# A change to a kernel

A Trainium2 kernel in raw Bass. Each change is traced through the code before it is run; then its result is given, and at the end why.

## The inputs

From the reference program:

~~~python
D_MODEL = 1024
BATCH = 1
SEQ = 256
DEPTH = 2
HEAD_DIM = 64
ROPE_THETA = 10000.0
NORM_EPS = 1e-6
NEG = -1e30
BRANCH_W = D_MODEL // 2
N_BRANCH = 4
NSA_HEADS = BRANCH_W // HEAD_DIM
NSA_KV = 2
NSA_R = NSA_HEADS // NSA_KV
CMP_LEN = 32
CMP_STRIDE = 16
CMP_HIDDEN = 256
SEL_LEN = 64
SEL_TOPK = 16
NSA_WINDOW = 512
SEL_Q_CHUNK = 32
FORCE_BONUS = 1e3
SWA_HEADS = BRANCH_W // HEAD_DIM
SWA_KV = 2
SWA_R = SWA_HEADS // SWA_KV
SWA_WINDOW = 128
Q_BLOCK = 128
CONV_CH = BRANCH_W
CONV_WIDTH = 31
POOL_CH = BRANCH_W
POOL_WINDOWS = (2, 4, 8, 16)
POOL_GROUPS = 4
POOL_GROUP_CH = POOL_CH // POOL_GROUPS
D_FF = ((8 * D_MODEL // 3) + 127) // 128 * 128
FFN_CONV_WIDTH = 3
IN_SIZES = (
    NSA_HEADS * HEAD_DIM,
    3 * 2 * NSA_KV * HEAD_DIM,
    3 * NSA_HEADS,
    SWA_HEADS * HEAD_DIM,
    2 * SWA_KV * HEAD_DIM,
    2 * CONV_CH,
    POOL_CH,
)
IN_COLS = sum(IN_SIZES)
DEPTH_2 = 1
CTX_LEN = 256
GRID_W = 64
SSD_HEADS = 16
SSD_HEAD_DIM = 64
SSD_GROUPS = 2
OFF_Z = 0
def setup_inputs(seed=0):
    out = dict(first_inputs(seed))
    for name, value in second_inputs(seed + 1).items():
        if name != "x":
            out[name + "_2"] = value
    return out
def setup_inputs(seed=0):
    import zlib
    import numpy as np
    out = dict(_drawn_inputs(seed))
    spreads = {}
    factors = {'swa_sinks': 4.641,
     'conv_b': 4.104,
     'conv_ln_b': 8.0,
     'ffn_conv_b': 4.75,
     'ctx_2': 8.0,
     'c_ctx_2': 7.734,
     'b_mod_2': 7.028,
     'conv_b_2': 8.0,
     'a_log_2': 3.998,
     'd_skip_2': 64.0,
     'ssd_norm_g_2': 28.351,
     'q_norm_g_2': 8.0,
     'k_norm_g_2': 8.0,
     'ln1_b_2': 2.768,
     'b_rg_2': 37.259,
     'b_re_2': 64.0,
     'ln2_b_2': 2.76}
    for name, (base, spread) in spreads.items():
        noise = np.random.default_rng([zlib.crc32(name.encode()), seed]).standard_normal(out[name].shape)
        drawn = base * np.exp(spread * noise) if base else spread * noise
        out[name] = jnp.asarray(drawn.astype(out[name].dtype))
    for name, factor in factors.items():
        out[name] = (out[name] * factor).astype(out[name].dtype)
    return out
~~~

## The kernel

This version passes the check below. Parts that the changes do not touch are left out, as marked.

~~~python
from contextlib import ExitStack
import numpy as np
import concourse.bass as bass
import concourse.mybir as mybir
F32 = mybir.dt.float32
F32R = mybir.dt.float32r
ALU = mybir.AluOpType
ACT = mybir.ActivationFunctionType
AX_X = mybir.AxisListType.X
P = 128
T = 256
TT = T // P
D = 1024
KD = D // P
LAYERS = 2
DH = 64
# ... lines 17 to 19 left out
SLOTS = 4
CH = 2048
DFF = 2816
FB = DFF // P
TAPS = 31
CMP_N = 15
N_LAYER_CHUNKS = 92
SPLITS = 3
FFN_CHUNKS = FB + FB // 2
MODS = 6 * KD
MOD_STEPS = MODS // (4 * LAYERS)
# ... lines 31 to 40 left out
])
ROWS, N_ROWS = offsets([("mix_post", D), ("ffn_post", D), ("sinks", 8)])
# ... lines 43 to 49 stand in the diff
    def put(name, value):
        at, width = CONST[name]
        c[:, at:at + width] = np.asarray(value, np.float32).reshape(P, width)
# ... lines 53 to 71 left out
    put("axial", np.stack([np.cos(ang), np.sin(ang), -np.sin(ang)], 1))
    put("pool_inv", np.broadcast_to(
# ... lines 74 to 79 stand in the diff
    def __init__(self, psum, filled, drained, region=REGION, ring=4):
        self.psum, self.filled, self.drained, self.region, self.ring = psum, filled, drained, region, ring
        self.jobs, self.turn, self.sum, self.next = {}, {}, {}, 0
    def plan(self, name, region=None, drains=1):
        if region is None:
            region, self.next = f"a{self.next % self.ring}", self.next + 1
        before, turn = self.sum.get(region, 0), self.turn.get(region, 0)
        self.jobs[name] = (region, turn + 1, before, before + drains)
        self.turn[region], self.sum[region] = turn + 1, before + drains
    def out(self, name):
        at, width = self.region[self.jobs[name][0]]
        return self.psum[:, at:at + width]
    def claim(self, pe, name):
        region, _, before, _ = self.jobs[name]
        if before:
            pe.wait_ge(self.drained[region], before)
    def fill(self, ins, name):
        ins.then_inc(self.filled[self.jobs[name][0]], 1)
    def wait_filled(self, eng, name):
        region, turn, _, _ = self.jobs[name]
        eng.wait_ge(self.filled[region], turn)
    def drain(self, ins, name):
        ins.then_inc(self.drained[self.jobs[name][0]], 1)
    def wait_drained(self, eng, name):
        region, _, _, after = self.jobs[name]
# ... lines 105 to 113 left out
            eng.wait_ge(self.sem, self.n - less)
def bc(ap, shape):
# ... lines 116 to 127 stand in the diff
        for t in range(TT):
            jobs.plan(("ht", c, t))
# ... lines 130 to 143 left out
    for kv in range(2):
        jobs.plan(("hid", kv))
    jobs.plan(("bg", 0))
    for kv in range(2):
# ... lines 148 to 160 left out
    for a, t, g in ITEMS:
        jobs.plan(("S", a, t, g), "s")
        for kb in range(t + 1):
            jobs.plan(("PT", a, t, g, kb), "t")
        if g == 1 and a >= 1:
# ... lines 166 to 171 stand in the diff
        for i in range(4):
            if (n, i) == (3, 2):
                for t in range(TT):
                    jobs.plan(("obT", t), drains=4)
            jobs.plan(("up", n, i))
# ... lines 177 to 195 stand in the diff
    drained = {r: sems(f"drained_{r}") for r in REGION}
    jobs = Jobs(psum, filled, drained)
# ... lines 198 to 203 left out
    flat_ready = sems("flat_ready")
# ... lines 205 to 222 left out
    f_part = sems("f_part")
    ffn_init = sems("ffn_init")
    gelued = sems("gelued")
    f_ready = sems("f_ready")
    x_ready = sems("x_ready")
    params = sems("params")
# ... lines 229 to 239 stand in the diff
    sc, pt = mem["sc"], mem["pt"]
# ... lines 241 to 243 left out
    hsum = pt_flat[:, 1024:1024 + 2 * T].rearrange("p (v t) -> p v t", v=2)
# ... lines 245 to 247 left out
    mixT, bglu, cpad, acc, tmp, mixS, split2 = (mem[k] for k in ("hT", "bglu", "cpad", "acc", "tmp", "mixS", "split2"))
    brS = {n: mem["brS"][:, :, i, :, :] for i, n in enumerate((0, 2, 3))}
    brS[1] = mem["br1"]
    cols, rows, const = mem["cols"], mem["rows"], mem["const"]
    def K(name, a=0, b=None):
        at, width = CONST[name]
        return const[:, at + a:at + (width if b is None else b)]
# ... lines 255 to 260 left out
    ident = K("ident")
# ... lines 262 to 270 left out
    sinkv = small[:, 192:200].rearrange("p (b j) -> p b j", b=2)
# ... lines 272 to 279 stand in the diff
        return first_ffn + n - n_up, split[:, (n - n_up) % SPLITS, :, :], SPLITS
    def split_hi(act, n):
        c, slot, turns = split_slot(n)
        if turns <= n < n_up or n >= n_up + turns:
            act.wait_ge(used[(c - turns) % SLOTS], l * (N_LAYER_CHUNKS // SLOTS) + ((c - turns) // SLOTS + 1))
        act.wait_ge(landed[c % SLOTS], (l * (N_LAYER_CHUNKS // SLOTS) + (c // SLOTS + 1)) * 16)
        act.activation(slot[:, 0, :], ring[:, c % SLOTS, :], ACT.Copy).then_inc(hi_ready, 1)
    def split_lo(dve, n):
        c, slot, _ = split_slot(n)
        dve.wait_ge(hi_ready, n + 1)
        dve.tensor_tensor(slot[:, 1, :], ring[:, c % SLOTS, :], slot[:, 0, :].bitcast(F32), ALU.subtract).then_inc(lo_ready, 1)
    with nc.Block() as block:
# ... lines 292 to 298 left out
        def _(pe):
            state = {"chunk": 0, "owed": None}
            def next_chunk():
                c = state["chunk"]
                state["chunk"] += 1
                pe.wait_ge(landed[c % SLOTS], (l * (N_LAYER_CHUNKS // SLOTS) + (c // SLOTS + 1)) * 16)
                return ring[:, c % SLOTS, :]
            def done_with(ins):
                ins.then_inc(used[(state["chunk"] - 1) % SLOTS], 1)
            def carry(ins):
                if state["owed"] is not None:
                    ins.then_inc(used[state["owed"]], 1)
                    state["owed"] = None
            def release(name):
                assert state["owed"] is None
                state["owed"] = (state["chunk"] - 1) % SLOTS
            def transpose4(name, blocks):
                jobs.claim(pe, name)
                out = jobs.out(name)
                for i, b in enumerate(blocks):
                    n = b.shape[1]
                    mm = pe.transpose(out[0:n, i * P:(i + 1) * P], b, ident)
# ... lines 321 to 347 stand in the diff
                jobs.fill(mm, ("modT", i))
            def mods(steps):
                for i in steps:
                    mod(i)
                    if i - 1 in steps:
                        mod_turn(i - 1)
# ... lines 354 to 360 left out
            for w in ("kv", "kv2", "q", "dq"):
                for half in range(2):
                    chunk = next_chunk().rearrange("p (k n) -> p k n", k=4)
# ... lines 364 to 388 left out
            def blocks_fm(name):
                chunk = next_chunk().rearrange("p (k m) -> p k m", k=KD)
                jobs.claim(pe, name)
                for b in range(2):
                    for k in range(KD):
                        mm = pe.matmul(jobs.out(name)[:, b * T:(b + 1) * T], chunk[:, k, b * P:(b + 1) * P], hT[:, k, :],
                                       start=(k == 0), stop=(k == KD - 1))
                        if k == 0:
                            carry(mm)
                jobs.fill(mm, name)
                return name
# ... lines 400 to 411 left out
            for kv in range(2):
                for half in range(2):
# ... lines 414 to 423 stand in the diff
                        done_with(mm)
                jobs.fill(mm, ("hid", kv))
                release(("hid", kv))
            release(blocks_fm(("bg", 0)))
            for kv in range(2):
# ... lines 429 to 436 stand in the diff
            release(blocks_fm(("bg", 1)))
            jobs.wait_drained(pe, ("hidT", 0))
# ... lines 439 to 444 left out
            jobs.wait_drained(pe, ("hidT", 1))
# ... lines 446 to 463 left out
            for t in range(TT):
# ... lines 465 to 469 left out
                jobs.fill(mm, ("cs", t))
# ... lines 471 to 478 stand in the diff
                    pe.wait_ge(cmp_p, t + 1)
# ... lines 480 to 564 left out
            for c in range(2):
                for half in range(2):
# ... lines 567 to 569 left out
                    for t in range(TT):
# ... lines 571 to 580 left out
                        if half == 1:
                            jobs.fill(mm, name)
                    if half == 0:
# ... lines 584 to 595 stand in the diff
                jobs.claim(pe, ("ffn", j))
                for b in range(2):
# ... lines 598 to 609 left out
            for i in range(FB // 2):
                hi, lo = (part.rearrange("p (k n) -> p k n", k=2) for part in next_split(n_up + FB + i))
                for k in range(2):
                    n = 2 * i + k
                    pe.wait_ge(f_ready, n + 1)
                    for t in range(TT):
                        for c in range(2):
# ... lines 617 to 622 left out
                            if n == FB - 1:
                                jobs.fill(mm, name)
# ... lines 625 to 633 stand in the diff
        @block.scalar
        def _(act):
            order = Signal(a_order)
            def square(src, out, total, sig):
                act.activation(out, src, ACT.Square, accum_out=total).then_inc(sig, 1)
# ... lines 639 to 643 left out
            def copy_out(name, dst, src=None, scale=1.0, func=ACT.Copy):
                jobs.wait_filled(act, name)
                jobs.drain(act.activation(dst, jobs.out(name) if src is None else src, func, scale=scale), name)
            def mods_out(steps):
# ... lines 648 to 654 stand in the diff
                    copy_out((w, t), proj[:, t, at:at + 512])
            copy_out("ga", small[:, 0:48], jobs.out("ga")[:, 0:48], func=ACT.Sigmoid)
# ... lines 657 to 660 left out
            for t in range(TT):
                copy_out(("qT", t), qTs[:, 0, :, t * P:(t + 1) * P], jobs.out(("qT", t)).rearrange("p (m t) -> p m t", m=4), 0.125)
# ... lines 663 to 669 stand in the diff
                copy_out(("rqT", t), qTs[:, 1, :, t * P:(t + 1) * P], jobs.out(("rqT", t)).rearrange("p (m t) -> p m t", m=4), 0.125)
                copy_out(("rdT", t), qTs[:, 2, :, t * P:(t + 1) * P], jobs.out(("rdT", t)).rearrange("p (m t) -> p m t", m=4), 0.125)
            for i in range(2):
                jobs.wait_filled(act, ("pool", i))
                for b in range(2):
                    n = 2 * i + b
                    jobs.drain(act.activation(brS[2][:, 0, n, :], jobs.out(("pool", i))[:, b * T:(b + 1) * T], ACT.Copy,
                                              scale=C("pool_s", n, n + 1)), ("pool", i))
            gate_at = {"n": 0}
            def gate_out(n):
                for _ in range(n):
# ... lines 681 to 686 stand in the diff
                act.wait_ge(masked, i + 1)
# ... lines 688 to 749 left out
            def post(kind, c, t):
                name = (kind, c, t)
                jobs.wait_filled(act, name)
                jobs.drain(act.activation(tm[:, t, c * 512:(c + 1) * 512], jobs.out(name), ACT.Copy), name)
                region, _, before, _ = jobs.jobs[name]
                act.wait_ge(drained[region], before + 1)
                jobs.drain(act.activation(jobs.out(name), jobs.out(name), ACT.Square, accum_out=ss4[:, t, c:c + 1]), name)
# ... lines 757 to 763 stand in the diff
                square(x[:, t, :], tm[:, t, :], ss[:, t:t + 1], squares)
            split_hi(act, n_up + 1)
# ... lines 766 to 770 left out
            for j in range(FB + 1):
# ... lines 772 to 780 left out
                if j >= 1:
                    u = hq[(j - 1) % 2][:, ((j - 1) // 2 % 2) * 512:((j - 1) // 2 % 2) * 512 + 512]
                    jobs.wait_drained(act, ("ffn", j - 1))
                    act.activation(u[:, 0:T], u[:, 0:T], ACT.Gelu_apprx_tanh).then_inc(gelued, 1)
                if j < FB:
                    split_hi(act, n_up + j + SPLITS)
            for n in range(FB + SPLITS, FFN_CHUNKS):
                split_hi(act, n_up + n)
# ... lines 789 to 795 stand in the diff
            conv = Signal(conv_done)
# ... lines 797 to 808 left out
            def mods_in(steps):
                for i in steps:
                    name = ("modT", i)
                    at = l * (4 * MOD_STEPS) + 4 * i
                    jobs.wait_filled(dve, name)
                    jobs.drain(dve.tensor_tensor(mem["modT"][:, bass.ds(at, 4), :], jobs.out(name)[:, 0:8].rearrange("p (b v) -> p b v", v=2),
                                                 bc(mem["cond"][:, bass.ds(at + 16, 4)].unsqueeze(2), [P, 4, 2]), ALU.add), name)
# ... lines 816 to 853 left out
            for g in range(4):
                src = cpad[:, g, :]
                for s in range(g + 1):
                    sh = 1 << s
                    lo = 2 * sh - 1
                    dst = bufs[s % 2]
                    order.up(dve.tensor_tensor(dst[:, lo:16 + T], src[:, lo:16 + T], src[:, lo - sh:16 + T - sh], ALU.add))
                    order.here(dve)
                    src = dst
                w = 2 << g
                out = pooled_in[:, g, :]
                order.up(dve.scalar_tensor_tensor(out=out, in0=src[:, 16:16 + T], scalar=1.0 / w, in1=cpad[:, g, 16:16 + T],
                                                  op0=ALU.mult, op1=ALU.subtract))
                order.here(dve)
# ... lines 868 to 883 stand in the diff
                order.up(dve.tensor_tensor(bglu[:, 2 * i:2 * i + 2, TAPS - 1:TAPS - 1 + T], bglu[:, 2 * i:2 * i + 2, TAPS - 1:TAPS - 1 + T],
# ... lines 885 to 978 left out
            def out_low(i):
                a, t, g = ITEMS[i]
                if a > 0 and g == 1:
# ... lines 982 to 984 left out
                    jobs.drain(dve.tensor_tensor(part[:, 1, :, :], jobs.out(("O", a, t)).rearrange("p (m t) -> p m t", m=4),
                                                 part[:, 0, :, :].bitcast(F32), ALU.subtract), ("O", a, t))
            for i in range(len(ITEMS) + 1):
# ... lines 988 to 992 left out
                    weigh(i - 1)
# ... lines 994 to 999 stand in the diff
            for t in range(TT):
# ... lines 1001 to 1004 left out
            for t in range(TT):
                dve.wait_ge(lnstd_ready, t + 1)
                jobs.drain(dve.tensor_scalar(ln_tm[:, t, :], jobs.out(("convT", t)), mv[:, t, 0:1], lnstd[:, t:t + 1],
# ... lines 1008 to 1010 left out
            for bi, n in enumerate(BRANCH_ORDER):
                dve.wait_ge(gates_ready, bi + 1)
                for i in range(4):
# ... lines 1014 to 1016 left out
                    if bi == 0:
                        dst = mixT[:, 2 * i:2 * i + 2, :].rearrange("p b t -> p (b t)")
                    else:
                        if k >= 2:
                            dve.wait_ge(mixed, k - 1)
                        dst = tmp[:, k % 2, :]
                        k += 1
                    jobs.drain(dve.tensor_tensor(dst, jobs.out(name), g2, ALU.mult), name)
                    if i % 2 == 1:
                        chunk = 2 * bi + i // 2
# ... lines 1027 to 1034 left out
            for i in range(4):
                dve.wait_ge(mix_hi, i + 1)
                dve.tensor_tensor(mixS[:, 1, 2 * i:2 * i + 2, :], mixT[:, 2 * i:2 * i + 2, :], mixS[:, 0, 2 * i:2 * i + 2, :].bitcast(F32),
                                  ALU.subtract).then_inc(mix_lo, 1)
            for n in range(9, n_up):
                split_lo(dve, n)
            def residual(kind, g, first):
                for t in range(TT):
# ... lines 1043 to 1045 left out
                    order.up(dve.scalar_tensor_tensor(out=tm[:, t, :], in0=tm[:, t, :], scalar=rstd[:, 2 + t:3 + t], in1=R(g),
                                                      op0=ALU.mult, op1=ALU.mult))
# ... lines 1048 to 1054 stand in the diff
            split_lo(dve, n_up + 1)
            def low_part(n):
# ... lines 1057 to 1059 left out
                dve.tensor_tensor(part[:, 1, :, :], hf32[:, n % 2, :].rearrange("p (m t) -> p m t", m=4), part[:, 0, :, :].bitcast(F32),
                                  ALU.subtract).then_inc(h_lo, 1)
            for n in range(2 * TT + 1):
                if n < 2 * TT:
# ... lines 1064 to 1068 left out
                    jobs.drain(dve.tensor_tensor(hf32[:, n % 2, :].rearrange("p (m t) -> p m t", m=4), jobs.out(name).rearrange("p (m t) -> p m t", m=4),
                                                 bc(C("g_ffn", 4 * c, 4 * c + 4).unsqueeze(2), [P, 4, P]), ALU.mult), name)
                    jobs.wait_drained(dve, name)
                    dve.sem_inc(scaled, 1)
# ... lines 1073 to 1079 stand in the diff
                for step in (1, 2):
                    for b in range(2):
# ... lines 1082 to 1087 left out
                        ins = dve.scalar_tensor_tensor(out=u[:, b * T + step:(b + 1) * T], in0=out[:, b * T:(b + 1) * T - step], scalar=w,
                                                       in1=u[:, b * T + step:(b + 1) * T], op0=ALU.mult, op1=ALU.add)
                        if step == 2 and b == 1:
                            jobs.drain(ins, ("ffn", j))
                        else:
                            order.up(ins)
                split_lo(dve, n_up + j + SPLITS)
# ... lines 1095 to 1101 stand in the diff
            def chain(ins):
                order.up(ins)
                order.here(pool)
            def inv_root(dst, total, n):
                chain(pool.tensor_scalar(msq[:, 0:2], total, 1.0 / n, EPS, ALU.mult, ALU.add))
                pool.tensor_tensor(dst, msq[:, 0:2], K("mhalf", 0, 2), ALU.pow).then_inc(rstd_ready, 1)
            pool.wait_ge(squares, TT)
# ... lines 1109 to 1114 stand in the diff
                    src = cdT[64 * par:64 * par + 64, m, :].rearrange("p (n r) -> p n r", r=16)
                    for half in range(2):
                        s = src[:, half:half + CMP_N, :].rearrange("p n (l r) -> p l n r", r=2)[:, :, :, par]
                        ps = C("pos", 16 * kv + 8 * half, 16 * kv + 8 * half + 8)[64 * par:64 * par + 64, :]
                        ins = pool.tensor_tensor(flat[64 * par:64 * par + 64, kv, 8 * half:8 * half + 8, m % 2, :], s,
                                                 bc(ps.unsqueeze(2), [64, 8, CMP_N]), ALU.add)
                        if half == 1:
                            ins.then_inc(flat_ready, 1)
# ... lines 1123 to 1128 left out
                pool.tensor_tensor(lnstd[:, t:t + 1], msq[:, 2:3], K("mhalf", 0, 1), ALU.pow).then_inc(lnstd_ready, 1)
                pool.wait_ge(lnstd_ready, t + 1)
            k = 0
            for n in BRANCH_ORDER[1:]:
                for i in range(4):
# ... lines 1134 to 1136 left out
                    dst = mixT[:, 2 * i:2 * i + 2, :].rearrange("p b t -> p (b t)")
                    pool.tensor_tensor(dst, dst, tmp[:, k % 2, :], ALU.add).then_inc(mixed, 1)
                    k += 1
            def post(kind, turn):
# ... lines 1141 to 1145 left out
                pool.tensor_tensor(rstd[:, 2:4], msq[:, 0:2], K("mhalf", 0, 2), ALU.pow).then_inc(rstd_ready, 1)
# ... lines 1147 to 1150 left out
            for j in range(FB):
                u = hq[j % 2][:, (j // 2 % 2) * 512:(j // 2 % 2) * 512 + 512]
# ... lines 1153 to 1163 stand in the diff
DX = 12
SEQ_TILES = 4
ALPHA = 2.0 ** 0.25
LN_EPS = 1e-5
EXPERTS = 16
EXPERT_STEP = 4
N_BLOCK2_CHUNKS = 2 + 6 + 4 + 4 + 8
COLS2, N_COLS2 = offsets([("conv_w", 5 * DX), ("conv_b", DX), ("ssd_g", 8), ("w_dt", KD * 32), ("w_r", KD * 20)])
ROWS2, N_ROWS2 = offsets([("ln1_g", D), ("ln1_b", D), ("ln2_g", D), ("ln2_b", D), ("dtb", 32), ("alog", 32), ("qn", DH), ("kn", DH),
                          ("br", 20), ("skip", 16)])
MEM2 = dict(z=(TT, 1024), y=(2, 1024), cols2=(N_COLS2,), rows2=(N_ROWS2,), sm=(960,), sm2=(950,), aT=(2, P), combT=(T,))
MEM2_MIX = dict(
    hT=(KD, 512), bcf=(4, 512), xs=(4, 1024), kv=(4, 512), xdt=(4, 1024), wx=(2, 1024), q=(TT, 1024), bt=(4, 256),
    kT=(2, 512), probs=(4, 1024), m=(4, 512), cb=(2, 2, 2, P),
)
MEM2_MOE_SPLIT = dict(split=(SPLITS, 2, CH), hfS=(2, KD, T), hidS=(2, 2, 512))
MEM2_MOE = dict(combB=(EXPERTS, T), pe=(2, 512), hid=(2, 512), hf=(KD, T))
STATES = [(0, 0), (1, 0), (2, 0), (1, 1), (0, 1), (3, 1)]
UNITS = [(t, g, quad) for t in range(TT) for g in range(2) for quad in range(2)]
HEAD_ITEMS = [(t, b, g) for t in range(TT) for b in range(8) for g in range(2)]
def plan_block2(jobs):
# ... lines 1185 to 1200 left out
        for half in range(2):
# ... lines 1202 to 1252 left out
def block2(nc, mem, ring, landed, used, wts, psum, sems, cols_dram, rows_dram, ctx_dram, out_dram):
# ... lines 1254 to 1256 left out
    jobs = Jobs(psum, filled, drained, region, ring=3)
# ... lines 1258 to 1297 left out
    split, hfS, hidS, combB, gated, hid, hf = (mem[k] for k in ("split", "hfS", "hidS", "combB", "pe", "hid", "hf"))
    H = mem["probs"]
    qT = H[:, 0:2, :].rearrange("p a (b t) -> p (a b) t", t=T)
    p, pt = (H[:, i, :].rearrange("p (b k) -> p b k", b=2) for i in (2, 3))
    hT, xdt, bcf, z, q, kv, xs, bt, wx, y, kT, m, cb = (mem[k] for k in (
        "hT", "xdt", "bcf", "z", "q", "kv", "xs", "bt", "wx", "y", "kT", "m", "cb"))
    x, const, cols, rows, sm = mem["x"], mem["const"], mem["cols2"], mem["rows2"], mem["sm"]
# ... lines 1305 to 1313 left out
    modT = mem["modT"]
# ... lines 1315 to 1319 left out
    sm2 = mem["sm2"]
# ... lines 1321 to 1339 left out
    aT = mem["aT"]
    combT = mem["combT"]
    def K(name, a=0, b=None):
        o, width = CONST[name]
        return const[:, o + a:o + (width if b is None else b)]
# ... lines 1345 to 1350 left out
    ident = K("ident")
# ... lines 1352 to 1373 left out
    with nc.Block() as block:
# ... lines 1375 to 1387 left out
        def _(pe):
            state = {"chunk": first, "owed": None}
            def next_chunk():
                c = state["chunk"]
                state["chunk"] += 1
                pe.wait_ge(landed[c % SLOTS], (c // SLOTS + 1) * 16)
                return ring[:, c % SLOTS, :]
            def carry(ins):
                if state["owed"] is not None:
                    ins.then_inc(used[state["owed"]], 1)
                    state["owed"] = None
            def done_with(ins):
                ins.then_inc(used[(state["chunk"] - 1) % SLOTS], 1)
# ... lines 1401 to 1411 left out
            def tokens(kind, tiles, names, halves=(0, 1)):
                for half in halves:
                    chunk = next_chunk().rearrange("p (k n) -> p k n", k=4)
# ... lines 1415 to 1599 left out
            pe.sem_inc(used[(state["chunk"] - 1) % SLOTS], 1)
# ... lines 1601 to 1656 left out
                pe.sem_inc(used[state["owed"]], 1)
# ... lines 1658 to 1676 left out
            def copy_out(name, dst, src=None, scale=1.0, func=ACT.Copy):
                jobs.wait_filled(act, name)
                jobs.drain(act.activation(dst, jobs.out(name) if src is None else src, func, scale=scale), name)
# ... lines 1680 to 1801 left out
        def _(dve):
# ... lines 1803 to 1879 left out
            def taps(b):
# ... lines 1881 to 1883 left out
                for n, k in enumerate((0, 1, 3, 4)):
                    sh = k - 2
                    lo, hi = max(0, -sh), T - max(0, sh)
                    ins = dve.scalar_tensor_tensor(out=dst[:, :, lo:hi], in0=src[:, :, lo + sh:hi + sh], scalar=C("conv_w", 5 * b + k, 5 * b + k + 1),
# ... lines 1888 to 2011 left out
            def residual(v, which, sources):
                for t in range(TT):
                    for c in range(2):
                        cs = slice(c * 512, (c + 1) * 512)
                        wait, src, done = sources(t, c)
# ... lines 2017 to 2057 left out
            four = bc(K("four").unsqueeze(1), [P, 2, 4])
# ... lines 2059 to 2089 left out
            for t in range(TT):
                ins = dve.tensor_tensor(comb[:, t, :].rearrange("p (g e) -> p g e", g=4), bc(goh[:, t, :].unsqueeze(2), [P, 4, 4]),
# ... lines 2092 to 2152 left out
        def _(pool):
# ... lines 2154 to 2158 left out
            for s in (1, 0):
                for c in range(2):
                    for t in range(TT):
                        jobs.wait_drained(pool, ("in", s, c, t))
                        dst = hT[:, 4 * c:4 * c + 4, (2 * s + t) * P:(2 * s + t + 1) * P]
# ... lines 2164 to 2167 left out
                pool.tensor_tensor(dst, scratch[:, 0:w], K("mhalf", 0, w), ALU.pow).then_inc(sig, 1)
# ... lines 2169 to 2210 left out
                    pool.tensor_tensor(lstd[:, t:t + 1], lms[:, 0:1], K("mhalf", 0, 1), ALU.pow).then_inc(ln_std, 1)
                    pool.wait_ge(ln_std, v * TT + t + 1)
            ln_roots(0)
            for c in range(2):
                for t in range(TT):
                    jobs.wait_drained(pool, ("hf", c, t))
                    dst = hf[:, 4 * c:4 * c + 4, t * P:(t + 1) * P]
# ... lines 2218 to 2225 left out
MEM_ATT = [
    ("qTs", (3, 4, T), F32), ("proj", (TT, 2048), F32), ("sc", (2, 4, T), F32), ("pt", (2, 2, 4, P), F32), ("rkT", (3, T), F32),
    ("vblk", (512,), F32), ("acc", (4, T), F32), ("tmp", (2, 512), F32), ("hidk", (2, 2, 16), F32), ("csc", (2, P), F32),
# ... lines 2229 to 2239 stand in the diff
        landed = [ctx.enter_context(nc.semaphore(f"landed_{s}")) for s in range(SLOTS)]
        used = [ctx.enter_context(nc.semaphore(f"used_{s}")) for s in range(SLOTS)]
# ... lines 2242 to 2247 stand in the diff
                for k, s, dtype in fields:
                    mem1[k] = stack.enter_context(nc.sbuf_tensor(f"sb_{k}", [P, *s], dtype))
# ... lines 2250 to 2260 left out
            with nc.Block() as block:
                @block.sync
                def _(sp):
                    sp.dma_start(mem["cond"][:, :], cond).then_inc(conditioned, 16)
                    for s in range(SLOTS):
                        sp.dma_start(ring[:, s, :], weights[s]).then_inc(landed[s], 16)
                        if s == 0:
                            sp.dma_start(mem["x"][:, :, :], x_in.rearrange("(t p) d -> p t d", p=P)).then_inc(loaded, 16)
                            sp.dma_start(mem["const"][:, :], const).then_inc(loaded, 16)
# ... lines 2270 to 2278 stand in the diff
                    pool.memset(mem1["cpad"][:, :, 0:16], 0.0).then_inc(zeroed, 1)
                    pool.wait_ge(zeroed, 5)
            layer_sems = []
            def sems(name):
                s = first.enter_context(nc.semaphore(name))
                layer_sems.append(s)
                return s
            with nc.Fori(0, LAYERS) as l:
                layer_block(nc, l, mem1, ring, landed, used, weights, psum, sems, cols, rows, loaded)
# ... lines 2288 to 2290 left out
        with ExitStack() as second:
# ... lines 2292 to 2298 left out
            def sems2(name):
                return second.enter_context(nc.semaphore(name))
            block2(nc, mem2, ring, landed, used, weights, psum, sems2, cols2, rows2, ctx_in, out)
# ... lines 2302 to 2304 left out
    return np.take(a, idx, axis=axis)
def to_cols(v):
    return v.reshape(-1, P).T
def k_split(w):
    return w.reshape(2, 4, P, 512).transpose(0, 2, 1, 3).reshape(2, P, CH)
def n_split(w):
# ... lines 2311 to 2316 stand in the diff
    kv = w[:, 512:1280]
    gate_val = i["ffn_w_up"][l].reshape(D, 2, FB, P).transpose(0, 2, 1, 3).reshape(D, 2 * DFF)
    br = i["w_branch"][l]
    br = {0: pairs(br[0], DH, 0), 1: br[1], 2: br[2], 3: pairs(br[3], DH, 0)}
    chunks = [
        *(mod[j] for j in EARLY_MODS), k_split(kv[:, 0:512]), k_split(np.concatenate([kv[:, 512:768], w[:, 1816:2072]], 1)),
        k_split(pairs(w[:, 0:512], DH)), k_split(pairs(w[:, 1304:1816], DH)),
# ... lines 2324 to 2333 stand in the diff
    fields = dict(
# ... lines 2335 to 2345 left out
def block2_inputs(i):
# ... lines 2347 to 2358 left out
    for e0 in range(0, EXPERTS, EXPERT_STEP):
        gu = [[n_split(i[k][0, e]) for k in ("w_gate_2", "w_up_2")] for e in range(e0, e0 + EXPERT_STEP)]
        down = [rows_split(i["w_down_2"][0, e]) for e in range(e0, e0 + EXPERT_STEP)]
# ... lines 2362 to 2373 left out
def lay_out(i):
    layers = [layer_inputs(l, i) for l in range(LAYERS)]
    chunks2, packed2, row2 = block2_inputs(i)
    return dict(
        cond=np.concatenate([np.stack([to_cols(i["c_2"][0]), to_cols(i["c_ctx_2"])], -1).reshape(P, 16), to_cols(i["b_mod_2"][0])], 1),
# ... lines 2379 to 2391 left out
~~~

## The check

Each version is built for the chip and then run in the instruction-level simulator with its race detector on. The run must end, and the outputs must be finite and agree with the reference within bounds. A version can fail by a data race, a semaphore race, a deadlock, NaN or inf, wrong values, a read of memory that it has not written, or a refusal by the build. The simulator fills memory that was never written with NaN and refuses most reads of bytes that still belong to an earlier tile.

## Change 1, to the kernel above

~~~diff
--- before.py
+++ after.py
@@ -43,7 +43,7 @@
 CONST, N_CONST = offsets([
     ("ident", P), ("tri_u", P), ("tri_l", P), ("ones", P), ("full_causal", 2 * P), ("band", 2 * P),
     ("cmp_mask", 32), ("cmp_valid", 2), ("blk8", 8), ("rope", 192), ("axial", 192),
-    ("pool_inv", 64), ("mhalf", 32), ("four", 4),
+    ("pool_inv", 64), ("mhalf", 32), ("four", 4), ("sel", 32),
 ])
 def constants():
     c = np.zeros((P, N_CONST), np.float32)
@@ -74,6 +74,7 @@
         [[1.0 / min(w, i + 1) for i in range(16)] for w in (2, 4, 8, 16)], (P, 4, 16)))
     put("mhalf", np.full((P, 32), -0.5))
     put("four", np.broadcast_to([4.0, 3.0, 2.0, 1.0], (P, 4)))
+    put("sel", q[:, None] % 32 == np.arange(32)[None, :])
     return c
 REGION = {**{f"a{i}": (i * 512, 512) for i in range(4)}, "s": (2048, 1024), "t": (3072, 512), "u": (3584, 512)}
 class Jobs:
@@ -116,12 +117,16 @@
     return ap.to_broadcast(shape)
 ATT = [("slc", 0, 0, 384), ("win", 0, 1, 640), ("swa", 1, 2, 896)]
 ITEMS = [(a, t, g) for t in range(TT) for a in range(3) for g in range(2)]
+def mid_mod_of(i):
+    return MID_MODS[i // 2] if i // 2 < len(MID_MODS) else None
+def mid_turn_of(i):
+    return MID_MODS[i // 2 - 1] if i % 2 == 0 and 1 <= i // 2 <= len(MID_MODS) else None
 def plan_mods(jobs, steps):
     for i in steps:
         jobs.plan(("mod", i))
         if i - 1 in steps:
             jobs.plan(("modT", i - 1))
-EARLY_MODS, LATE_MODS, END_MODS = range(0, 2), range(2, 5), range(5, MOD_STEPS)
+EARLY_MODS, MID_MODS = range(0, 2), range(2, MOD_STEPS)
 def plan_layer(jobs):
     plan_mods(jobs, EARLY_MODS)
     for c in range(2):
@@ -166,6 +171,11 @@
             jobs.plan(("O", a, t), "u", drains=2)
     for i in range(16):
         jobs.plan(("gate", i))
+        step = mid_mod_of(i)
+        if step is not None and i % 2 == 0:
+            jobs.plan(("mod", step))
+        if mid_turn_of(i) is not None:
+            jobs.plan(("modT", mid_turn_of(i)))
     for t in range(TT):
         jobs.plan(("convT", t))
     for n in BRANCH_ORDER:
@@ -177,19 +187,14 @@
     for c in range(2):
         for t in range(TT):
             jobs.plan(("wo", c, t), drains=2)
-    plan_mods(jobs, LATE_MODS)
     for c in range(2):
         for t in range(TT):
             jobs.plan(("hf", c, t))
-    jobs.plan(("modT", LATE_MODS[-1]))
     for j in range(FB):
         jobs.plan(("ffn", j))
     for t in range(TT):
         for c in range(2):
             jobs.plan(("down", c, t), f"a{2 * t + c}", drains=2)
-    for i in END_MODS:
-        jobs.plan(("mod", i), "t")
-        jobs.plan(("modT", i), "u")
 BRANCH_ORDER = (2, 0, 3, 1)
 def layer_block(nc, l, mem, ring, landed, used, wts, psum, sems, cols_dram, rows_dram, loaded):
     filled = {r: sems(f"filled_{r}") for r in REGION}
@@ -229,11 +234,13 @@
     v_order, a_order, g_order = sems("v_order"), sems("a_order"), sems("g_order")
     x, tm, hT, proj, gates, qTs, rkT = (mem[k] for k in ("x", "tm", "hT", "proj", "gates", "qTs", "rkT"))
     kd = gates[:, 0:1024].rearrange("p (t m r d) -> p t m r d", t=2, m=4, r=2)
-    flat = gates[:, 0:960].rearrange("p (v l g n) -> p v l g n", v=2, g=2, n=CMP_N)
+    flat32 = gates[:, 0:1024].rearrange("p (v l c) -> p v l c", v=2, c=32)
+    flat = flat32[:, :, :, 0:2 * CMP_N].rearrange("p v l (g n) -> p v l g n", g=2)
     cdT = gates[:, 2048:3072].rearrange("p (m t) -> p m t", m=4)
     rtmp = gates[:, 3072:4480]
     rot = gates[:, 4480:7296].rearrange("p (t c) -> p t c", t=2)
-    hfT, fT, split, f32 = (mem[k] for k in ("hfT", "fT", "split", "f32"))
+    hfT, fT, split = (mem[k] for k in ("hfT", "fT", "split"))
+    f32 = mem["cpad"][:, 0, 16:16 + T]
     hf32 = mem["hq"][:, :, 0:512]
     hq = [mem["hq"][:, 0, :], mem["hq"][:, 1, :]]
     hidk, hidv, kblk, vblk = mem["hidk"], mem["hidv"], mem["kblk"], mem["vblk"]
@@ -272,8 +279,8 @@
     msq = small[:, 184:188]
     csc = mem["csc"]
     n_up = 12
-    first_ffn = N_LAYER_CHUNKS - 1 - 2 * len(END_MODS) - FFN_CHUNKS
-    first_up = first_ffn - 2 * len(LATE_MODS) - n_up
+    first_ffn = N_LAYER_CHUNKS - 1 - FFN_CHUNKS
+    first_up = first_ffn - n_up
     def split_slot(n):
         if n < n_up:
             return first_up + n, split2[:, n % 2, :, :], 2
@@ -321,27 +328,29 @@
                     if i == 0 and len(blocks) > 1:
                         carry(mm)
                 jobs.fill(mm, name)
+            def mod_half(i, half):
+                name = ("mod", i)
+                if half == 0:
+                    jobs.claim(pe, name)
+                chunk = next_chunk().rearrange("p (k n) -> p k n", k=4)
+                for k in range(4):
+                    mm = pe.matmul(jobs.out(name)[32 * k:32 * k + 32, :], mem["cvec"][:, 4 * half + k, :], chunk[:, k, :],
+                                   start=(half == 0), stop=(half == 1))
+                    if k == 0:
+                        carry(mm)
+                if half == 1:
+                    jobs.fill(mm, name)
+                release(name)
             def mod(i):
-                name = ("mod", i)
-                jobs.claim(pe, name)
-                for half in range(2):
-                    chunk = next_chunk().rearrange("p (k n) -> p k n", k=4)
-                    for k in range(4):
-                        mm = pe.matmul(jobs.out(name)[0:2, :], mem["cvec"][:, 2 * (4 * half + k):2 * (4 * half + k) + 2], chunk[:, k, :],
-                                       start=(half == 0 and k == 0), stop=(half == 1 and k == 3))
-                        if k == 0:
-                            carry(mm)
-                    if half == 0:
-                        done_with(mm)
-                jobs.fill(mm, name)
-                release(name)
+                mod_half(i, 0)
+                mod_half(i, 1)
             def mod_turn(i):
                 jobs.wait_drained(pe, ("mod", i))
                 if i == 0:
                     pe.wait_ge(loaded, 32)
                 jobs.claim(pe, ("modT", i))
                 for b in range(4):
-                    mm = pe.matmul(jobs.out(("modT", i))[:, 2 * b:2 * b + 2], mem["mrow"][0:2, i % 2, b * P:(b + 1) * P], ident[0:2, 0:2],
+                    mm = pe.matmul(jobs.out(("modT", i))[:, 2 * b:2 * b + 2], mem["mrow"][:, i % 2, b * P:(b + 1) * P], K("sel", 0, 2),
                                    start=True, stop=True)
                     if b == 0:
                         carry(mm)
@@ -414,10 +423,10 @@
                     chunk = next_chunk().rearrange("p (l h) -> p l h", l=8)
                     if half == 0:
                         jobs.claim(pe, ("hid", kv))
-                        pe.wait_ge(flat_ready, 4 * kv + 4)
+                        pe.wait_ge(flat_ready, 4 * kv + 5)
                     for lp in range(8):
-                        mm = pe.matmul(jobs.out(("hid", kv))[0:2 * CMP_N, 0:T], flat[:, kv, 8 * half + lp, :, :].rearrange("p g n -> p (g n)"),
-                                       chunk[:, lp, :], start=(half == 0 and lp == 0), stop=(half == 1 and lp == 7))
+                        mm = pe.matmul(jobs.out(("hid", kv))[32 * (lp % 4):32 * (lp % 4) + 32, 0:T], flat32[:, kv, 8 * half + lp, :],
+                                       chunk[:, lp, :], start=(half == 0 and lp < 4), stop=(half == 1 and lp >= 4))
                         if lp == 0:
                             carry(mm)
                     if half == 0:
@@ -429,8 +438,8 @@
                 jobs.wait_drained(pe, ("hid", kv))
                 jobs.claim(pe, ("hidT", kv))
                 for ht in range(2):
-                    mm = pe.matmul(jobs.out(("hidT", kv))[:, 32 * ht:32 * ht + 2 * CMP_N], hsum[0:2 * CMP_N, kv, ht * P:(ht + 1) * P],
-                                   ident[0:2 * CMP_N, 0:2 * CMP_N], start=True, stop=True)
+                    mm = pe.matmul(jobs.out(("hidT", kv))[:, 32 * ht:32 * ht + 2 * CMP_N], hsum[:, kv, ht * P:(ht + 1) * P],
+                                   K("sel", 0, 2 * CMP_N), start=True, stop=True)
                     if ht == 0:
                         carry(mm)
                 jobs.fill(mm, ("hidT", kv))
@@ -471,8 +480,13 @@
             gate_at = {"n": 0}
             def gate_chunks(n):
                 for _ in range(n):
-                    if gate_at["n"] < 16:
-                        release(blocks_fm(("gate", gate_at["n"])))
+                    i = gate_at["n"]
+                    if i < 16:
+                        release(blocks_fm(("gate", i)))
+                        if mid_mod_of(i) is not None:
+                            mod_half(mid_mod_of(i), i % 2)
+                        if mid_turn_of(i) is not None:
+                            mod_turn(mid_turn_of(i))
                         gate_at["n"] += 1
             def cmp_out():
                 for t in range(TT):
@@ -584,12 +598,10 @@
                         done_with(mm)
                     else:
                         release(("wo", c, 1))
-            mods(LATE_MODS)
             for c in range(2):
                 for t in range(TT):
                     pe.wait_ge(normed, TT + t + 1)
                     transpose4(("hf", c, t), [tm[:, t, (4 * c + i) * P:(4 * c + i + 1) * P] for i in range(4)])
-            mod_turn(LATE_MODS[-1])
             pe.wait_ge(h_lo, 2 * TT)
             for j in range(FB):
                 hi, lo = (part.rearrange("p (k m) -> p k m", k=KD) for part in next_split(n_up + j))
@@ -625,9 +637,8 @@
                 if i < FB // 2 - 1:
                     done_with(mm)
             release(("down", 1, 1))
-            for i in END_MODS:
-                mod(i)
-                mod_turn(i)
+            jobs.wait_filled(pe, ("down", 1, 1))
+            pe.sem_inc(used[state["owed"]], 1)
             next_chunk()
             pe.sem_inc(used[(state["chunk"] - 1) % SLOTS], 1)
             assert state["chunk"] == N_LAYER_CHUNKS, state
@@ -648,7 +659,7 @@
                 for i in steps:
                     if i >= 2:
                         jobs.wait_filled(act, ("modT", i - 2))
-                    copy_out(("mod", i), mem["mrow"][0:2, i % 2, :], jobs.out(("mod", i))[0:2, :])
+                    copy_out(("mod", i), mem["mrow"][:, i % 2, :])
             mods_out(EARLY_MODS)
             for w, at in (("kv", 0), ("kv2", 512), ("q", 1024), ("dq", 1536)):
                 for t in range(TT):
@@ -663,7 +674,15 @@
             for i in range(2):
                 copy_out(("ba", i), bglu[:, 2 * i:2 * i + 2, TAPS - 1:TAPS - 1 + T], jobs.out(("ba", i)).rearrange("p (b t) -> p b t", b=2))
             for kv in range(2):
-                copy_out(("hid", kv), hsum[0:2 * CMP_N, kv, :], jobs.out(("hid", kv))[0:2 * CMP_N, 0:T], func=ACT.Gelu_apprx_tanh)
+                copy_out(("hid", kv), hsum[:, kv, :], jobs.out(("hid", kv))[:, 0:T])
+            for kv in range(2):
+                for ht in range(2):
+                    src = jobs.out(("hidT", kv))[:, 32 * ht:32 * ht + 2 * CMP_N].rearrange("p (g n) -> p g n", g=2)
+                    if kv == 0:
+                        dst = hidk[:, ht, :, 0:CMP_N]
+                    else:
+                        dst, src = hidv[:, ht, :].rearrange("p (j g n) -> p j g n", j=4, g=2)[:, :, :, 0:CMP_N], bc(src.unsqueeze(1), [P, 4, 2, CMP_N])
+                    copy_out(("hidT", kv), dst, src, func=ACT.Gelu_apprx_tanh)
             for i in range(2):
                 copy_out(("bg", i), sg[:, i, :], func=ACT.Sigmoid)
             for t in range(TT):
@@ -681,6 +700,8 @@
                     i = gate_at["n"]
                     if i < 16:
                         copy_out(("gate", i), gates[:, i * 512:(i + 1) * 512])
+                        if mid_mod_of(i) is not None and i % 2 == 1:
+                            mods_out([mid_mod_of(i)])
                         gate_at["n"] += 1
             def exps(i):
                 a, t, g = ITEMS[i]
@@ -757,7 +778,6 @@
             for c in range(2):
                 for t in range(TT):
                     post("wo", c, t)
-            mods_out(LATE_MODS)
             split_hi(act, n_up)
             for t in range(TT):
                 act.wait_ge(x_ready, t + 1)
@@ -789,7 +809,6 @@
             for t in range(TT):
                 for c in range(2):
                     post("down", c, t)
-            mods_out(END_MODS)
         @block.vector
         def _(dve):
             order = Signal(v_order)
@@ -868,16 +887,6 @@
                 order.up(dve.tensor_tensor(out[:, 0:16], src[:, 16:32], K("pool_inv", 16 * g, 16 * g + 16), ALU.mult))
                 order.here(dve)
                 dve.tensor_tensor(out[:, 0:16], out[:, 0:16], cpad[:, g, 16:32], ALU.subtract).then_inc(pooled, 1)
-            for kv in range(2):
-                jobs.wait_filled(dve, ("hidT", kv))
-                for ht in range(2):
-                    src = jobs.out(("hidT", kv))[:, 32 * ht:32 * ht + 2 * CMP_N].rearrange("p (g n) -> p g n", g=2)
-                    if kv == 0:
-                        ins = dve.tensor_copy(hidk[:, ht, :, 0:CMP_N], src)
-                    else:
-                        ins = dve.tensor_copy(hidv[:, ht, :].rearrange("p (j g n) -> p j g n", j=4, g=2)[:, :, :, 0:CMP_N],
-                                              bc(src.unsqueeze(1), [P, 4, 2, CMP_N]))
-                    jobs.drain(ins, ("hidT", kv))
             for i in range(2):
                 jobs.wait_drained(dve, ("bg", i))
                 jobs.wait_drained(dve, ("ba", i))
@@ -994,6 +1003,9 @@
                 if i >= 2:
                     out_low(i - 2)
                 conv_steps(10)
+                turned = {1: 0, 3: 1, 4: 2, 6: 3}
+                if i in turned:
+                    mods_in([MID_MODS[turned[i]]])
             out_low(len(ITEMS) - 1)
             split_lo(dve, 0)
             conv_steps(4 * TAPS)
@@ -1048,7 +1060,6 @@
                     order.here(dve)
                     dve.tensor_tensor(x[:, t, :], x[:, t, :], tm[:, t, :], ALU.add).then_inc(x_ready, 1)
             residual("wo", "mix_post", 2)
-            mods_in(LATE_MODS[:-1])
             split_lo(dve, n_up)
             dve.wait_ge(squares, 2 * TT)
             norm_tiles(3)
@@ -1073,7 +1084,6 @@
                 if n >= 1:
                     low_part(n - 1)
             split_lo(dve, n_up + 2)
-            mods_in(LATE_MODS[-1:])
             for j in range(FB):
                 u = hq[j % 2][:, (j // 2 % 2) * 512:(j // 2 % 2) * 512 + 512]
                 out = jobs.out(("ffn", j))
@@ -1095,7 +1105,6 @@
             for n in range(FB + SPLITS, FFN_CHUNKS):
                 split_lo(dve, n_up + n)
             residual("down", "ffn_post", 4)
-            mods_in(END_MODS)
         @block.gpsimd
         def _(pool):
             order = Signal(g_order)
@@ -1109,6 +1118,7 @@
             inv_root(rstd[:, 0:2], ss[:, 0:2], D)
             for t in range(TT):
                 jobs.wait_drained(pool, ("cd", t))
+            pool.memset(flat32[:, :, :, 2 * CMP_N:32], 0.0).then_inc(flat_ready, 1)
             for m in range(4):
                 kv = m // 2
                 for par in range(2):
@@ -1153,11 +1163,11 @@
                 pool.wait_ge(gelued, j + 1)
                 if j:
                     pool.wait_ge(f_ready, j)
-                pool.tensor_tensor(f32[:, :], u[:, 0:T], u[:, T:2 * T], ALU.mult).then_inc(f_part, 1)
+                pool.tensor_tensor(f32, u[:, 0:T], u[:, T:2 * T], ALU.mult).then_inc(f_part, 1)
                 pool.wait_ge(f_part, 2 * j + 1)
-                pool.tensor_copy(fT[:, 0, j, :], f32[:, :]).then_inc(f_part, 1)
+                pool.tensor_copy(fT[:, 0, j, :], f32).then_inc(f_part, 1)
                 pool.wait_ge(f_part, 2 * j + 2)
-                pool.tensor_tensor(fT[:, 1, j, :], f32[:, :], fT[:, 0, j, :].bitcast(F32), ALU.subtract).then_inc(f_ready, 1)
+                pool.tensor_tensor(fT[:, 1, j, :], f32, fT[:, 0, j, :].bitcast(F32), ALU.subtract).then_inc(f_ready, 1)
             pool.wait_ge(rstd_ready, 3)
             post("down", 4)
 HEADS = 16
@@ -2229,11 +2239,11 @@
     ("cpT", (2, P), F32),
 ]
 MEM_UP = [("split2", (2, 2, CH), F32R), ("mixS", (2, KD, T), F32R)]
-MEM_FFN = dict(hq=(2, 1024), f32=(T,))
+MEM_FFN = dict(hq=(2, 1024))
 MEM_FFN_SPLIT = dict(split=(SPLITS, 2, CH), hfT=(2, KD, T), fT=(2, FB, T))
 def build_program(nc, x_in, ctx_in, cond, weights, cols, rows, cols2, rows2, const, out):
     with ExitStack() as ctx:
-        keep = dict(x=(TT, D), const=(N_CONST,), cond=(16 + MODS,), cvec=(16,), modT=(MODS, 2))
+        keep = dict(x=(TT, D), const=(N_CONST,), cond=(16 + MODS,), cvec=(KD, 32), modT=(MODS, 2))
         mem = {k: ctx.enter_context(nc.sbuf_tensor(f"sb_{k}", [P, *s], F32)) for k, s in keep.items()}
         ring = ctx.enter_context(nc.sbuf_tensor("ring", [P, SLOTS, CH], F32))
         psum = ctx.enter_context(nc.psum_tensor("psum", [P, 4096], F32))
@@ -2242,6 +2252,7 @@
         loaded = ctx.enter_context(nc.semaphore("loaded"))
         conditioned = ctx.enter_context(nc.semaphore("conditioned"))
         zeroed = ctx.enter_context(nc.semaphore("zeroed"))
+        cleared = ctx.enter_context(nc.semaphore("cleared"))
         with ExitStack() as first:
             mem1 = {**mem, **{k: first.enter_context(nc.sbuf_tensor(f"sb_{k}", [P, *s], F32)) for k, s in MEM.items()}}
             def place(stack, fields):
@@ -2270,9 +2281,11 @@
                 @block.scalar
                 def _(act):
                     act.wait_ge(conditioned, 16)
-                    act.activation(mem["cvec"][:, :], mem["cond"][:, 0:16], ACT.Silu).then_inc(zeroed, 1)
+                    act.wait_ge(cleared, 1)
+                    act.activation(mem["cvec"][:, :, 0:2], mem["cond"][:, 0:16].rearrange("p (k v) -> p k v", v=2), ACT.Silu).then_inc(zeroed, 1)
                 @block.gpsimd
                 def _(pool):
+                    pool.memset(mem["cvec"][:, :, :], 0.0).then_inc(cleared, 1)
                     pool.memset(mem1["hidv"][:, :, :], 0.0).then_inc(zeroed, 1)
                     pool.memset(mem1["kblk"][:, :], 0.0).then_inc(zeroed, 1)
                     pool.memset(mem1["bglu"][:, :, 0:TAPS - 1], 0.0).then_inc(zeroed, 1)
@@ -2311,6 +2324,14 @@
     return w.reshape(KD, P, -1, 256).transpose(2, 1, 0, 3).reshape(-1, P, CH)
 def rows_split(w):
     return w.reshape(-1, 2, P, D).transpose(0, 2, 1, 3).reshape(-1, P, CH)
+def gates_and_mods(gate, mod):
+    out = []
+    for n in range(16):
+        out.append(gate[n:n + 1])
+        step = mid_mod_of(n)
+        if step is not None:
+            out.append(mod[step][n % 2:n % 2 + 1])
+    return out
 def layer_inputs(l, i):
     mod = [k_split(i["w_mod_2"][0][:, (l * MOD_STEPS + j) * 512:(l * MOD_STEPS + j + 1) * 512]) for j in range(MOD_STEPS)]
     w = i["w_in"][l]
@@ -2324,10 +2345,10 @@
         n_split(w[:, 3096:3608]), n_split(w[:, 2072:2584]),
         i["nsa_cmp_w1"][l].reshape(2, 2, 8, P, 256).transpose(0, 1, 3, 2, 4).reshape(4, P, CH),
         n_split(w[:, 2584:3096]),
-        n_split(i["w_gate"][l]),
+        *gates_and_mods(n_split(i["w_gate"][l]), mod),
         *[br[n].reshape(4, P, 2, 512).transpose(2, 1, 0, 3).reshape(2, P, CH) for n in BRANCH_ORDER],
-        k_split(i["w_o"][l][:, 0:512]), k_split(i["w_o"][l][:, 512:1024]), *(mod[j] for j in LATE_MODS),
-        n_split(gate_val), rows_split(i["ffn_w_down"][l]), *(mod[j] for j in END_MODS), np.zeros((1, P, CH), np.float32),
+        k_split(i["w_o"][l][:, 0:512]), k_split(i["w_o"][l][:, 512:1024]),
+        n_split(gate_val), rows_split(i["ffn_w_down"][l]), np.zeros((1, P, CH), np.float32),
     ]
     pos = i["nsa_cmp_pos"][l].reshape(2, 16, 2, DH).transpose(2, 3, 0, 1).reshape(P, 32)
     w2 = i["nsa_cmp_w2"][l].reshape(2, 2, P, DH).transpose(2, 0, 1, 3).reshape(P, 256)
~~~

### Trace

1. Hunks in order.
- `CONST` gains `("sel", 32)`; `constants` fills it.
- `MID_MODS` (steps 2 to 5) replaces `LATE_MODS`/`END_MODS`; `plan_layer` plans their jobs among the 16 gates.
- `flat32` gives `flat` a pitch of 32; `f32` becomes a slice of `cpad`.
- `first_ffn` and `first_up` are recomputed.
- `mod_half` writes four 32-row blocks of one bank; `mod_turn` and `hidT` sum them through `sel`; `hid` uses the same layout.
- `flat_ready` threshold 4kv+5; Gelu moves to `hidT`, whose copies move from DVE to ACT.
- `gate_chunks`, `gate_out` and the DVE item loop carry mod work; late and end blocks go.
- PE tail: `wait_filled` plus `sem_inc`.
- Pool memset of the `flat32` tail; `cvec` becomes (8, 32) with a `cleared` semaphore; chunks are reordered.

2. Chunk order. Early mods take 4, the four k_split pairs 8, the next four entries 2+2+4+2, so gates begin at 22. Sixteen gates and 8 mod halves end at 46; branches 8 and `w_o` 4 end at 58; FFN 33 ends at 91; the zero chunk makes 92. `first_ffn` = 92-1-33 = 58 and `first_up` = 46, which match. `gates_and_mods` emits gate n, then `mod[step][n % 2:n % 2 + 1]` for n below 8; PE runs `blocks_fm` then `mod_half(step, i % 2)`. Same order.

3. Mod arithmetic and bits. `jobs.out(name)[32 * k:32 * k + 32, :]` starts at 0, 32, 64, 96, with `start=(half == 0)`. Could one start clear another block's sum? The Trainium skill's PSUM page says `first_mm` clears the bank only over the 32-partition quadrants written, and each k owns one quadrant. The gate between halves is planned in another ring region. Half 1 accumulates properly.

4. Sum across quadrants. `sel[p, j]` is 1 where p % 32 = j, so `mrow` times `K("sel", 0, 2)` adds rows v, 32+v, 64+v, 96+v. Are all 128 rows finite? `cvec` is zeroed by Pool before ACT writes columns 0:2, ordered by `act.wait_ge(cleared, 1)`. The unused output rows are therefore 0, and `copy_out` writes all of `mrow`. `zeroed` still gets one from ACT and four from Pool, matching 5. The definition of `q` in `constants` is left out; the expression needs it to be the partition index.

5. Compressed hidden. Blocks lp%4 each take two lp per half; start at half 0, lp<4; stop at half 1, lp>=4. Stationary columns 30 and 31 come from the memset. `flat_ready`: memset 1, then four increments per kv, giving 5 and 9, which equal `4 * kv + 5`. Pool's per-core order with full-core completion covers the earlier instructions. Does the memset, reaching column 1023, hit `kd` while it is read? It follows `jobs.wait_drained(pool, ("cd", t))` for both t, hence the transposes of `kd`.

6. Gelu after the sum: `hid` is copied linearly, `sel` sums 128 rows into [128, 30], and ACT applies Gelu, the correct order. Drains on `hidT` stay two per kv. ACT sequence: hid 0, hid 1, hidT 0, hidT 1, bg 0, bg 1. PE sequence: hid, bg 0, hidT, bg 1. Does PE need bg 0 drained before hidT 1? Regions r, r+1, r+2, r+3, then hidT 1 on r (hid 0) and bg 1 on r+1 (hid 1): both drained by ACT earlier. No cycle. `hidv` operands have three free dims with a zero step in the source; four-dimensional patterns are the instruction's layout, and ACT reads PSUM.

7. `hsum` now fills 128 partitions of `pt_flat` columns 1024:1536. Neighbouring aliases on lines 241 to 247 are left out; the columns themselves did not move.

8. Used/owed chain. `mod_half` carries at k=0 and releases; `mod_turn` carries at b=0; each release meets `owed` None. After wo, chunk 57 is owed until the first `hf` transpose. ACT before that needs only chunks 58 and 59, hence 54 and 55 freed; chunk 61 (needing 57) is split inside the FFN loop. At the tail, chunk 90 is freed after `wait_filled(pe, ("down", 1, 1))`, whose fill sits on the last matmul, and chunk 91 follows.

9. Removed waits. The late `mods_out` stood before `split_hi(act, n_up)`, which may overlay `split2`. `post` still waits for every wo fill, so PE has finished reading; DVE follows through `hi_ready`.

10. `f32` on `cpad[:, 0, 16:16 + T]`: Pool writes after `gelued`, which follows DVE's FFN drains, long after the pooling reads. Columns 0:16 stay zero for the next layer.

11. Gate interleave. Ring positions: g0 0, m2 1, g1 2, g2 3, m3 4, T2 5, g3 6, g4 7, m4 8, T3 9, g5 10, g6 11, m5 12, T4 13, g7 14, g8 15, T5 16, g9 17. T3 needs T2 drained (DVE item 1), T4 needs T3 (item 3), g9 needs T4 (item 4). PE's turn at gate 2 needs ACT past gate 1. Could DVE at item 1 wait for a gate that PE reaches only after a later DVE item? The calls to `gate_chunks` and `gate_out` are left out, so the printed lines show no cycle and cannot exclude one. `mods_out(5)` waits for modT 3, filled at gate 4, before its own gate 7.

12. Space in block 2, assuming MIX and MOE share. Kept: x 8192, const 1454 floats = 5816, cond 256, cvec 1024, modT 384, ring 32768: 48440. `MEM2` 11338 floats = 45352. `MEM2_MIX` 29696 floats = 118784, above MOE's 106496. Total 212576, plus about 32 of padding, against about 212,800. It fits by under 400 bytes if the left-out lines allocate nothing more. In the layer's FFN part, growth is 1088 less 1024 for `f32`.

13. The arithmetic, bits, chunk counts and semaphore thresholds close. The riskiest new access is the half-open mod bank, closed by the quadrant rule and `jobs.claim`. The remaining risk is a cycle in the gate schedule, then the tight space. A pass is forecast.

Verdict before the run: it passes the check (chance of passing: 72 in 100).

### Result

The version was refused by the build.

~~~text
AssertionError: ran out of SBUF while allocating tensor sb2_cb (dt.float32[128, 2, 2, 2, 128]); need 4096B, have 3808B (base=225536, top=229344)
  line 2410, in kernel: build_program(nc, out=out, **args)
  line 2308, in build_program: mem2[k] = phase.enter_context(nc.sbuf_tensor(f"sb2_{k}", [P, *s], F32))
~~~

## Trying a fix

The build stops at `sb2_cb`: it needs 4096 bytes per partition and 3808 remain between base=225536 and top=229344, so 288 are missing. `cb` is the last field of `MEM2_MIX`. Change 1 enlarged two tensors of `keep`, which stay allocated through block 2: `const` by 32 floats (128 bytes) and `cvec` from 16 to 256 floats (960 bytes). Without those 1088 bytes, 4896 remained. Step 12's total missed about 500 bytes, likely alignment or left-out allocations. The `cvec=(KD, 32)` line set the fault off. A repair must leave at least 288 bytes more free when `sb2_cb` is allocated. Every printed use of `cvec` lies in the first phase, and the two layers compute all 12 mod steps, so its lifetime belongs in the stack `first`. That keeps the quadrant layout, its zero columns and every block 2 shape.

~~~diff
--- before.py
+++ after.py
@@ -2244,5 +2244,5 @@
 def build_program(nc, x_in, ctx_in, cond, weights, cols, rows, cols2, rows2, const, out):
     with ExitStack() as ctx:
-        keep = dict(x=(TT, D), const=(N_CONST,), cond=(16 + MODS,), cvec=(KD, 32), modT=(MODS, 2))
+        keep = dict(x=(TT, D), const=(N_CONST,), cond=(16 + MODS,), modT=(MODS, 2))
         mem = {k: ctx.enter_context(nc.sbuf_tensor(f"sb_{k}", [P, *s], F32)) for k, s in keep.items()}
         ring = ctx.enter_context(nc.sbuf_tensor("ring", [P, SLOTS, CH], F32))
@@ -2255,5 +2255,5 @@
         cleared = ctx.enter_context(nc.semaphore("cleared"))
         with ExitStack() as first:
-            mem1 = {**mem, **{k: first.enter_context(nc.sbuf_tensor(f"sb_{k}", [P, *s], F32)) for k, s in MEM.items()}}
+            mem1 = {**mem, **{k: first.enter_context(nc.sbuf_tensor(f"sb_{k}", [P, *s], F32)) for k, s in {**MEM, "cvec": (KD, 32)}.items()}}
             def place(stack, fields):
                 for k, s, dtype in fields:
@@ -2283,8 +2283,8 @@
                     act.wait_ge(conditioned, 16)
                     act.wait_ge(cleared, 1)
-                    act.activation(mem["cvec"][:, :, 0:2], mem["cond"][:, 0:16].rearrange("p (k v) -> p k v", v=2), ACT.Silu).then_inc(zeroed, 1)
+                    act.activation(mem1["cvec"][:, :, 0:2], mem["cond"][:, 0:16].rearrange("p (k v) -> p k v", v=2), ACT.Silu).then_inc(zeroed, 1)
                 @block.gpsimd
                 def _(pool):
-                    pool.memset(mem["cvec"][:, :, :], 0.0).then_inc(cleared, 1)
+                    pool.memset(mem1["cvec"][:, :, :], 0.0).then_inc(cleared, 1)
                     pool.memset(mem1["hidv"][:, :, :], 0.0).then_inc(zeroed, 1)
                     pool.memset(mem1["kblk"][:, :], 0.0).then_inc(zeroed, 1)
~~~

Closing `first` now returns the 1024 bytes of `cvec`, so 4832 should remain for the 4096 of `cb`, leaving 736. The first phase keeps the same total, and `layer_block` still finds `cvec` through `mem1`. A use of `cvec` in left-out block 2 lines would raise a missing key, which is unlikely because its shape changed without an edit there. The larger risk is a gate-schedule cycle or a race that the refusal hid. Chance of passing: 80 in 100.

The patched version failed with a data race.

~~~text
RaceCondition: Serialization hazard (Pool instruction with Q7 core 4 writing SBUF partitions 64-79 then Pool instruction with Q7 core 0 writing SBUF partitions 64-79): the earlier instruction is Pool instruction #13 and engine Pool is only synchronized with Pool instructions through #12 when the current instruction issues; two Q7 cores both reading, or both writing, the same 16 SBUF partitions at the same time can corrupt data and hang the Pool engine (seen on trn2 hardware). Make the Pool engine wait for the earlier instruction's completion before it issues the current one.
Earlier instruction:
I-4870 :  PL Memset wait:S[drained_a2]>=5 out=[dt.float32@sb_gates_set+30:[[8192, 128], [32, 32], [1, 2]]] mode=Const constant=0  update:S[flat_ready]++1
Current instruction:
[cut]
~~~

### A second try, on top of the first

The allocation refusal is gone; a second fault that it hid now shows. Pool instruction #13 is the `flat32` memset: offset 30, all 128 partitions, so core 4 writes 64-79. The description of the current instruction is cut, but it writes 64-79 with core 0, which fits the `tensor_tensor` for `par` 1: its operands start at partition 64, and cores count from there. The pool is synchronized only through #12. Change 1 added the memset without a wait; step 5's appeal to per-core order fails because two different cores serve these partitions. The repair makes Pool wait for the memset before the `m` loop. Its own `flat_ready` increment supplies a count of 1, as the first of that semaphore. The `cvec` memset needs nothing more: `cleared` and `zeroed` order it before the layers.

~~~diff
--- before.py
+++ after.py
@@ -1120,4 +1120,5 @@
                 jobs.wait_drained(pool, ("cd", t))
             pool.memset(flat32[:, :, :, 2 * CMP_N:32], 0.0).then_inc(flat_ready, 1)
+            pool.wait_ge(flat_ready, 1)
             for m in range(4):
                 kv = m // 2
~~~

The wait reaches the memset's completion before any half-width write, so no second core can be on partitions 64-79. The later `flat_ready` increments are issued after the wait, and the thresholds 5 and 9 stay exact. The layer semaphores must start each layer at zero, which the unchanged absolute counts already require. No cycle arises, since the memset waits only for `cd`. What remains is a later race or a gate-schedule deadlock not yet reached. Chance of passing: 80 in 100.

The patched version passed the check.

The pass shows that both patches cure their faults for the check; the patched version was not run on a chip. The first frees room by lifetime and gives up nothing of the change. The wait gives up only the overlap of the memset with the first adds. Correction: the first try blames "likely alignment or left-out allocations" for about 500 bytes, but these are the 512 of a wrong sum of the printed `CONST`.

## Why change 1 failed

The rule for the refusal: all tensors that live together must fit one partition, about 208 KiB after the descriptor scratch, as the Trainium skill's SBUF page states. Before the change the mixing phase fitted because the kept set was smaller; dropping `f32` helps only the FFN phase.

The Trainium skill's GPSIMD page adds that consecutive Pool instructions are no barrier between cores. Before the change no full-width memset stood directly in front of the adds that start at partition 64.

On a chip. The build refuses this version, so no program exists and nothing reaches a chip.

The trace in hindsight. Step 12 went to the right place and added it wrongly. It took `const` as "1454 floats = 5816". The `CONST` list sums to 512 for the first four entries, 512 for `full_causal` and `band`, 42 for `cmp_mask`, `cmp_valid` and `blk8`, 384 for `rope` and `axial`, and 132 for `pool_inv`, `mhalf`, `four` and `sel`: 1582 floats, 6328 bytes. The count lost 128 floats, 512 bytes. With them the total is 213088, already above the figure of about 212,800 that the step itself used, so "It fits by under 400 bytes" becomes a certain refusal from printed shapes. A margin below 400 bytes called for adding the list again. The other sums of that step recount correctly.

Step 5 closed the `flat32` memset by "Pool's per-core order". That order holds for one core, but the memset starts at partition 0 and the adds for `par` 1 at partition 64, so the cores differ. The run after the first try reported that race, and the added wait removed it. The cycle that step 13 feared in the gate schedule does not appear: the patched version leaves that schedule unchanged and passes.

To carry over. When a change widens tensors that stay allocated through a later phase, add up that phase's bytes entry by entry, constant table included. Recount every list when the margin is smaller than one entry of it.
